# A change to a kernel

A Trainium2 kernel in raw Bass. Each change is traced through the code before it is run; then its result is given, and at the end why.

## The inputs

From the reference program:

~~~python
D_MODEL = 1024
BATCH = 1
SEQ = 256
DEPTH = 2
MEM_LEN = 256
EPS = 1e-6
Q_BLOCK = 128
A_HEADS = 8
A_QK_DIM = 64
A_V_DIM = 2 * A_QK_DIM
A_WIDTH = A_HEADS * A_V_DIM
B_WIDTH = D_MODEL // 2
CONV_W = 3
C_HEADS = 12
C_DIM = 128
C_WIDTH = C_HEADS * C_DIM
X_HEADS = 4
X_DIM = 128
X_WIDTH = X_HEADS * X_DIM
EVEN_MIX = A_WIDTH + B_WIDTH + X_WIDTH
ODD_MIX = C_WIDTH + X_WIDTH
EVEN_IN = 4 * A_WIDTH + 4 * B_WIDTH + 2 * X_WIDTH
ODD_IN = 4 * C_WIDTH + C_HEADS + 2 * X_WIDTH
DEPTH_2 = 1
GRID_W = 64
CTX_LEN = 256
HEAD_DIM = 64
ATTN_HEADS = 8
ATTN_KV_HEADS = 2
GQA_GROUP = ATTN_HEADS // ATTN_KV_HEADS
RET_HEADS = 8
ATTN_WIDTH = ATTN_HEADS * HEAD_DIM
KV_WIDTH = ATTN_KV_HEADS * HEAD_DIM
RET_WIDTH = RET_HEADS * HEAD_DIM
MIX_WIDTH = ATTN_WIDTH + RET_WIDTH
IN_PROJ_WIDTH = ATTN_WIDTH + 2 * KV_WIDTH + 4 * RET_WIDTH
FFN_HIDDEN = -(-8 * D_MODEL // (3 * 256)) * 256
N_MOD = 6
QBLOCK = 128
RET_CHUNK = 128
ROPE_BASE = 10000.0
ATTN_SCALE = HEAD_DIM ** -0.5
def setup_inputs(seed=0):
    out = dict(first_inputs(seed))
    for name, value in second_inputs(seed + 1).items():
        if name != "x":
            out[name + "_2"] = value
    return out
def setup_inputs(seed=0):
    import zlib
    import numpy as np
    out = dict(_drawn_inputs(seed))
    spreads = {}
    factors = {'e_norm_g': 3.112,
     'e_a_q_norm_g': 8.0,
     'e_a_k_norm_g': 8.0,
     'e_a_out_norm_g': 7.789,
     'e_b_conv_b': 8.0,
     'e_x_q_norm_g': 8.0,
     'e_x_k_norm_g': 8.0,
     'e_mem_norm_g': 8.0,
     'o_norm_g': 8.0,
     'o_c_q_norm_g': 8.0,
     'o_c_k_norm_g': 8.0,
     'o_x_q_norm_g': 8.0,
     'o_x_k_norm_g': 8.0,
     'o_mem_norm_g': 8.0,
     'g_post_mix_2': 200.0,
     'g_pre_ffn_2': 86.31,
     'g_post_ffn_2': 190.879,
     'q_norm_g_2': 64.0,
     'k_norm_g_2': 64.0,
     'ctx_2': 3.382,
     'c_ctx_2': 3.86,
     'b_mod_2': 8.0,
     'g_pre_mix_2': 8.0,
     'ret_decay_fwd_2': 8.0,
     'ret_decay_bwd_2': 8.0}
    for name, (base, spread) in spreads.items():
        noise = np.random.default_rng([zlib.crc32(name.encode()), seed]).standard_normal(out[name].shape)
        drawn = base * np.exp(spread * noise) if base else spread * noise
        out[name] = __import__('jax').numpy.asarray(drawn.astype(out[name].dtype))
    for name, factor in factors.items():
        out[name] = (out[name] * factor).astype(out[name].dtype)
    return out
~~~

## The kernel

This version passes the check below. Parts that the changes do not touch are left out, as marked.

~~~python
import math
from contextlib import ExitStack
import numpy as np
import concourse.bass as bass
from concourse import mybir
F32 = mybir.dt.float32
F32R = mybir.dt.float32r
ACT = mybir.ActivationFunctionType
ALU = mybir.AluOpType
AX = mybir.AxisListType
P = 128
D = 1024
T = 256
NT = T // P
KT = D // P
CW = 512
SUBK = 2
RAWK = 4
RAW_SLOTS, SPLIT_SLOTS, LEAD = 3, 4, 3
EPS = 1e-6
LAM_INIT = 0.8 - 0.6 * math.exp(-0.3 * 0)
FFN = 2816
EVEN_Y, ODD_Y, MIX_Y = 2048, 2048, 1024
# ... lines 24 to 27 left out
CONST = {}
def constants():
# ... lines 30 to 37 left out
    pos = np.arange(T).reshape(NT, P).T.astype(np.float32)
    parts["expo"] = np.concatenate([pos + 1, T - pos, T - 1 - pos, pos], axis=1)
    at, out = 0, []
# ... lines 41 to 44 left out
    first = np.concatenate(out, axis=1)
# ... lines 46 to 54 left out
    cc = np.concatenate([c, c], axis=1).reshape(NT, P, 64).transpose(1, 0, 2).reshape(P, -1)
    ss = np.concatenate([-s, s], axis=1).reshape(NT, P, 64).transpose(1, 0, 2).reshape(P, -1)
    return first, ret, np.ascontiguousarray(np.concatenate([cc, ss], axis=1))
class Step:
    def __init__(self, kind, panel=None, sub=None, h=None, src=None, dst=None, waits=(), xn=None, ready=None,
                 key=None, scale=None, bias=None, half=None, tile=None, gs=None, c=None, h_evac=None, gate=None,
# ... lines 61 to 67 stand in the diff
        self.tile, self.gs, self.c, self.h_evac, self.gate = tile, gs, c, h_evac, gate
        self.gate_tile, self.tiles, self.prev_s, self.part = gate_tile, tiles, prev_s, part
        self.what, self.after, self.rows, self.chunk, self.u, self.ctx = what, after, rows, chunk, u, ctx
# ... lines 71 to 77 stand in the diff
class Sub:
    def __init__(self, i, panel, k0, nk, first, last, waits):
        self.i, self.panel, self.k0, self.nk, self.waits = i, panel, k0, nk, waits
        self.first, self.last = first, last
class Load:
    def __init__(self, i, w, row, nk, col, ncols, read):
        self.i, self.w, self.row, self.nk, self.col, self.ncols, self.read = i, w, row, nk, col, ncols, read
class Head:
    def __init__(self, type, g, j, tile, ready, gain=None, rows=None, part=0, base=0, kT_sb=None):
        self.type, self.g, self.j, self.tile, self.ready = type, g, j, tile, ready
        self.gain, self.rows, self.part, self.base, self.kT_sb = gain, rows, part, base, kT_sb
class Plan:
    def __init__(self):
        self.steps = []
        self.count = {}
# ... lines 93 to 95 left out
        self.src = {}
        self.tile_ready = {}
        self.later = {}
        self.pos = 0
# ... lines 100 to 102 left out
        self.pending = {}
    def tick(self, st, *names):
        for n in names:
            self.count[n] = self.count.get(n, 0) + 1
            st.on[n] = self.count[n]
    def step(self, kind, **kw):
        st = Step(kind, **kw)
        self.steps.append(st)
        return st
    def uses(self, st, bank, by):
        st.free[bank] = self.busy.get(bank)
        self.busy[bank] = (by, st.on[by])
    def next_acc(self, st, by):
        st.acc = self.acc_uses % 2
        st.free["acc"] = self.busy.get(("acc", st.acc))
        self.busy[("acc", st.acc)] = (by, st.on[by])
        self.acc_uses += 1
    def panel(self, w, col, ncols, src, evac, orient="tok", kts=KT, opened=False, order=None, **kw):
        pan = Panel(w, col, ncols, src, orient, kts)
        ev = Step("evac_" + evac, panel=pan, **kw)
        ticks = {"norm": ("sq_ready", "ms_ready", "rstd_ready", "qk_evac"), "copy": ("v_evac",),
                 "gate": ("tanh_ready", "gate_ready"), "conv_h": ("v_evac",), "conv_c": ("conv_u",),
                 "conv_b": ("v_evac",), "conv_z": ("tanh_ready", "gate_ready"),
                 "resid": ("resid_done",), "forget": ("forget_in",),
# ... lines 127 to 133 stand in the diff
                 "mix": "v_evac", "ffa": "gate_ready", "ffb": "ytmp_ready"}
        pan.ev, pan.ticks, pan.frees = ev, ticks[evac], frees[evac]
        pan.acc = self.acc_uses % 2
        pan.free_acc = self.busy.get(("acc", pan.acc))
        self.acc_uses += 1
        pan.done = 0
        if not opened:
            for a, b in order or [(0, kts)]:
                self.parts(pan, a, b)
        return ev
    def parts(self, pan, first, end):
        for k0 in range(first, end, SUBK):
            nk = min(SUBK, end - k0)
            first = pan.done == 0
            pan.done += nk
            waits = []
            if first:
                waits += [pan.free_acc] if pan.free_acc else []
            if pan.src in self.src:
                waits.append(("rt_lo", self.src[pan.src] - (k0 < 4)))
            if pan.src == "y":
                waits.append(("y_ready", max(self.tile_ready[k] for k in range(k0, k0 + nk))))
            sub = Sub(len(self.subs), pan, k0, nk, first, pan.done == pan.kts, waits)
            self.subs.append(sub)
            self.steps.append(Step("sub", sub=sub))
            if sub.last:
                ev = pan.ev
                ev.done, ev.acc = len(self.subs), pan.acc
# ... lines 162 to 168 stand in the diff
                if ev.kind in ("evac_gate", "evac_conv_z"):
                    for k in range(ev.tile, ev.tile + pan.ncols // P):
                        self.gated[k] = ev.on["gate_ready"]
                if ev.dst:
                    assert not self.pending.get(ev.dst[0]), ev.dst
                if ev.kind == "evac_ffb":
                    for k in ev.tiles:
                        self.tile_ready[k] = ev.on["y_ready"]
            self.run_due(self.pos)
            self.pos += 1
    def at(self, pos, make, rank=0):
        self.later.setdefault(max(pos, self.pos), []).append((rank, len(self.steps), make))
# ... lines 181 to 186 left out
    def norm_rows(self, src, dst, *waits):
        st = self.step("rows_norm", src=src, dst=dst, waits=waits)
# ... lines 189 to 191 left out
    def transposed(self, xn, ready, key, scale, bias=None):
# ... lines 193 to 199 left out
        self.src[key] = st.on["rt_lo"]
# ... lines 201 to 203 left out
        self.pending[h.g] = self.pending.get(h.g, 0) + 1
        kind = h.type
# ... lines 206 to 221 left out
        def f3(part=0):
# ... lines 223 to 240 left out
                self.tile_ready[h.tile] = h.f4.on["y_ready"]
# ... lines 242 to 245 left out
                self.tile_ready[h.tile] = h.f4.on["y_ready"]
# ... lines 247 to 252 left out
            self.tile_ready[h.tile] = h.f5.on["y_ready"]
        def due(at, make, rank=0):
# ... lines 255 to 282 left out
    def load(self, what, after=0, rows=0):
        st = self.step("load", what=what, after=after, rows=rows)
        self.tick(st, "loaded_" + what)
        return st
    def mod(self, pos, chunk, ctx=False, gate=False):
        pos = max(pos, self.pos) + max(pos, self.pos) % 2
# ... lines 289 to 308 left out
def make_plan(stop=None):
    pl = Plan()
    def heads(kind, g, evs, base, n, tile0, gap=4, **kw):
        ready = [(s, e.on[s]) for e in evs for s in ("qk_evac", "v_evac") if s in e.on]
# ... lines 313 to 317 left out
    st = pl.norm_rows("g0", "g0", ("loaded_x0", 16), ("loaded_x1", 16))
    pl.transposed("g0", st.on["rows_ready"], "x", ROW["e_norm"])
    pl.step("setup_gains")
    W = "e_w_in"
# ... lines 322 to 347 left out
    ev = pl.panel(W, 5632, CW, "x", "conv_z", "col", tile=8)
    st = pl.step("conv", gate=ev.on["gate_ready"], v_evac=pl.count["v_evac"])
    pl.tick(st, "ytmp_ready", "yhi_ready", "y_ready")
    for k in range(8, 12):
        pl.tile_ready[k] = st.on["y_ready"]
# ... lines 353 to 358 left out
    st = pl.norm_rows("h", "gates", *pl.residual())
# ... lines 360 to 362 left out
    pl.tile_ready = {}
    W = "o_w_in"
    pl.panel(W, 6144, 12, "x", "forget")
    st = pl.step("forget_sum")
# ... lines 367 to 402 left out
    V = "w_in_2"
    pl.panel(V, 512, 256, "side", "ctxkv")
    outs = [pl.panel("o_w_out", c * CW, CW, "y", "resid", kts=ODD_Y // P, c=c, opened=True) for c in range(2)]
    for c, a, e in ((0, 12, 16), (0, 0, 8), (1, 12, 16), (0, 8, 12), (1, 0, 12)):
        pl.parts(outs[c].panel, a, e)
    assert not any(pl.pending.values())
    if stop == 2:
        pl.flush()
        pl.step("store")
        return finish(pl)
    pl.load("ret", after=pl.count["o_ps"])
    st = pl.norm_rows("h", "gates", *pl.residual())
# ... lines 415 to 420 stand in the diff
        st = pl.step("ctx_state", v_evac=v_evac)
# ... lines 422 to 447 stand in the diff
    for k in (4, 6):
        for o in outs:
# ... lines 450 to 459 stand in the diff
    pl.load("post_ffn", after=pl.count["o_ps"])
    st = pl.norm_rows("h", "gates", *pl.residual())
    pl.step("mod_cols", which="ffn", mod_sb=pl.count["mod_sb"])
    pl.transposed("gates", st.on["rows_ready"], "x", "ffn_A", "ffn_B")
    pl.mod(pl.mod(pl.pos + 8, 10, gate=True), 11, gate=True)
    for j in range(0, FFN, CW):
        n = min(CW, FFN - j)
        slot = (j // CW) % 2
        a = pl.panel("w_ffn_in", j, n, "x", "ffa", "col", tile=4 * slot)
# ... lines 469 to 479 stand in the diff
    ready = [("rope_done", rq[1].on["rope_done"]), ("v_evac", rq[2].on["v_evac"])]
    qfb = {}
    decay, score, out = {}, {}, {}
    def ret_q():
        st = pl.step("ret_q", rope_done=pl.count["rope_done"])
        pl.tick(st, "qfb_ready")
        qfb["ready"] = st.on["qfb_ready"]
    def ret_decay(h):
        st = decay[h] = pl.step("ret_decay", h=h)
        st.am_read = score[h - 2].on["am_ready"] if h >= 2 else 0
# ... lines 490 to 513 left out
    def ret_norm(half):
        st = pl.step("ret_norm", half=half, ret_sb=pl.count["ret_sb"], gate_ready=pl.gated[4])
# ... lines 516 to 520 left out
            pl.tile_ready[k] = st.on["y_ready"]
# ... lines 522 to 530 left out
    for st in steps:
# ... lines 532 to 543 left out
        elif st.kind in ("scores", "evac_rope", "evac_normrope") or (st.kind == "pv" and st.h.type == "A"):
# ... lines 545 to 555 left out
    for st in pl.steps:
# ... lines 557 to 567 left out
    for st in out:
# ... lines 569 to 583 left out
    pl.steps, pl.raws = out, raws
# ... lines 585 to 594 left out
def program(nc, w, out, stop=None):
    first_c, ret_c, rope_c = constants()
    pl = make_plan(stop)
    ctx = ExitStack()
    with ctx:
        place = [(nc.sbuf_base + 31) // 32 * 32]
        def sb(name, shape, dtype=F32, at=None):
            off = place[0] if at is None else at
            t = nc.alloc_sbuf_tensor_at(name, shape, dtype, offset=off)
            if at is None:
                place[0] += (int(np.prod(shape[1:])) * 4 + 31) // 32 * 32
            return t
# ... lines 607 to 616 left out
        g0, g1 = sb("g0", [P, 3072]), sb("g1", [P, 3072])
        gates = sb("gates", [P, 16, T])
        h_res = sb("h_res", [P, NT, D])
# ... lines 620 to 623 left out
        scr = sb("scr", [P, 1024])
# ... lines 625 to 631 left out
        cst = sb("cst", [P, nfirst])
        rows1, rows2 = macc[:, 0, 0:P], macc[0:9, 0, P:2 * P]
        cols = sb("cols", [P, P + 9])
        gain = {n: sb("gain_" + n, [P, 1]) for n in ("A", "ex", "C", "ox", "aon")}
        neglam = sb("neglam", [P, 1])
        lam_rows = ptb[:, 0:256]
        scol = sb("scol", [P, 16])
        modc = sb("modc", [P, 2, 48])
# ... lines 640 to 645 stand in the diff
        fx, fe, logf = sb("fx", [P, NT, 12]), sb("fe", [P, NT, 12]), sb("logf", [P, NT, 12])
        cumq = sb("cumq", [P, NT, 12])
        cumT = macc[0:12, 1, 0:T]
        dec = sb("dec", [P, 4, NT, 8])
        assert place[0] <= nc.sbuf_usable_end, place[0] - nc.sbuf_usable_end
        scratch = nc.dram_tensor("cum_scratch", (12, T), F32, kind="Internal").ap()
        groups = {"g0": g0, "g1": g1, "g2": g2}
        def grp(name, part):
            return groups[name][:, part * 1024:(part + 1) * 1024]
        def const(name, a=0, b=None):
            at, n = CONST[name]
# ... lines 657 to 660 left out
        rows_of = {"g0": g0[:, 0:2048].rearrange("p (t d) -> p t d", t=NT), "h": h_res[:, :, :],
# ... lines 662 to 678 left out
        mixed = g0[:, 0:2048].rearrange("p (t d) -> p t d", t=NT)
        post_gain = (g0[:, 2048:3072], g1[:, 0:1024])
        acc = ctx.enter_context(nc.psum_tensor("acc", [P, 4, CW], F32))
        spsum = ctx.enter_context(nc.psum_tensor("spsum", [P, 2, CW], F32))
        tp = ctx.enter_context(nc.psum_tensor("tp", [P, CW], F32))
        opsum = ctx.enter_context(nc.psum_tensor("opsum", [P, CW], F32))
        S = {n: ctx.enter_context(nc.semaphore(n)) for n in SEMS}
        def acc2(a, n=CW):
            return acc[:, 2 * a:2 * a + 2, 0:n]
# ... lines 688 to 709 left out
        def _(sp):
            for t in range(NT):
                sp.dma_start(rows_of["g0"][:, t, :], w["x"][0, t * P:(t + 1) * P, :]).then_inc(S[f"loaded_x{t}"], 16)
            for r in pl.raws:
                if r.i >= RAW_SLOTS:
                    sem, n = pl.raws[r.i - RAW_SLOTS].read
                    sp.wait_ge(S[sem], n)
# ... lines 717 to 726 stand in the diff
        def _(pe):
            mm, tr = nc.tensor.matmul, nc.tensor.transpose
            def wait(pair):
                if pair:
                    pe.wait_ge(S[pair[0]], pair[1])
            def sub(st):
                s, pan = st.sub, st.sub.panel
                for pair in s.waits:
                    wait(pair)
# ... lines 736 to 758 left out
                last.then_inc(S["sub_done"], 1)
# ... lines 760 to 763 left out
            def rows_T(st):
                wait(st.free["acc"])
                pe.wait_ge(S["rows_ready"], st.ready)
# ... lines 767 to 772 left out
            def qkT_(st):
                h = st.h
                wait(st.free["tp"])
                for pair in h.ready:
                    wait(pair)
# ... lines 778 to 784 left out
            def scores(st):
                h = st.h
                pe.wait_ge(S["qkT_sb"], st.qkT_sb)
                for b in h.banks:
                    wait(st.free[b])
# ... lines 790 to 800 left out
                else:
                    p0 = h.part * 64
                    pe.wait_ge(S["kT_sb"], h.kT_sb)
# ... lines 804 to 807 left out
            def PT(st):
                h = st.h
                pe.wait_ge(S["p_ready"], st.p_ready)
                wait(st.free["tp"])
# ... lines 812 to 820 left out
            def pv(st):
                h = st.h
                pe.wait_ge(S["PT_sb"], st.PT_sb)
                wait(st.free["o"])
                for pair in h.ready:
                    wait(pair)
# ... lines 827 to 849 left out
            def mod_out(st):
                pe.wait_ge(S["mod_read"], st.mod_read)
                wait(st.free["tp" if st.gate else "o"])
# ... lines 853 to 861 left out
            def forget_sum(st):
                pe.wait_ge(S["logf_ready"], st.on["logf_ready"])
                wait(st.free["o"])
# ... lines 865 to 871 left out
            def ctx_state(st):
                pe.wait_ge(S["kfb_ready"], st.on["kfb_ready"])
                wait(st.free["o"])
# ... lines 875 to 880 left out
            def gqa_kT(st):
                for pair in st.ready:
                    wait(pair)
                wait(st.free["tp"])
                for i, k in enumerate((ctx_k[:, 0, :], ctx_k[:, 1, :], lat_k[:, 0, :], lat_k[:, 1, :])):
                    last = tr(tp[:, i * P:(i + 1) * P], k, ident)
                last.then_inc(S["kT_ps"], 1)
            def ret_T(st):
                wait(st.free["tp"])
                for pair in st.ready:
                    wait(pair)
                for i in (0, 1):
                    src = grp("g1", i).rearrange("p (t n) -> p t n", t=NT)
# ... lines 894 to 896 left out
            def ret_T2(st):
                wait(st.free["tp"])
# ... lines 899 to 903 left out
            def ret_scores(st):
                pe.wait_ge(S["qkT_sb"], st.qkT_sb)
                wait(st.free[f"s{st.h % 2}"])
# ... lines 907 to 911 left out
            def ret_pv(st):
                pe.wait_ge(S["am_ready"], st.am_ready)
                pe.wait_ge(S["qkT_sb"], st.qkT_sb)
                wait(st.free["o"])
# ... lines 916 to 922 left out
            def ret_norm(st):
                pe.wait_ge(S["rn_ready"], st.on["rn_ready"])
                wait(st.free["tp"])
# ... lines 926 to 938 left out
        def _(act):
# ... lines 940 to 945 left out
            act.dma_start(lam_rows, w["vec_all"][:, 0:256].to_broadcast([P, 256])).then_inc(S["loaded_first"], 16)
            act.dma_start(vecs[:, :], w["vec_all"][:, 256:284].to_broadcast([P, 28])).then_inc(S["loaded_first"], 16)
            act.dma_start(cst[:, n_id:nfirst], w["const_first"][:, n_id:nfirst]).then_inc(S["loaded_first"], 16)
            def wait(pair):
                if pair and pair[1] > 0:
                    act.wait_ge(S[pair[0]], pair[1])
            def link(ins):
                chain[0] += 1
                ins.then_inc(S["act_chain"], 1)
                act.wait_ge(S["act_chain"], chain[0])
# ... lines 956 to 964 stand in the diff
                    ins = f(scr[:, 0:x.shape[1]], x, ACT.Square, accum_out=stat(st, 0)[:, t:t + 1])
                    if t + 1 < len(parts):
                        link(ins)
                ins.then_inc(S["sq_ready"], 1)
            def setup_gains(st):
                act.wait_ge(S["lam_in"], 1)
                f(small[:, 2, 14:16], small[:, 2, 12:14], ACT.Exp).then_inc(S["lam_exp"], 1)
# ... lines 972 to 974 left out
            def split(st):
                s = st.sub
                raw_wait(act, s.raw)
                if s.i >= SPLIT_SLOTS:
                    act.wait_ge(S["sub_done"], s.i - SPLIT_SLOTS + 1)
                n = s.panel.ncols
# ... lines 981 to 990 stand in the diff
                    wait(("rt_ps", st.on["rt_ps"]))
                    c = scale_cols(st.scale)
                    for k in range(4):
                        last = f(hi[:, k, :], acct(st.acc)[:, k, :], ACT.Copy,
                                 scale=c[:, 4 * st.half + k:4 * st.half + k + 1])
                else:
                    wait(("rt_tmp", st.on["rt_tmp"]))
                    last = nc.scalar.copy(hi, scr[:, :].rearrange("p (k t) -> p k t", t=T))
                last.then_inc(S["rt_hi"], 1)
            def evac_norm(st):
                act.wait_ge(S["sub_done"], st.done)
                before_squares(st)
                f(scr[:, :].rearrange("p (t n) -> p t n", t=NT), acc2(st.acc), ACT.Square).then_inc(S["sq_ready"], 1)
            def evac_copy(st):
                act.wait_ge(S["sub_done"], st.done)
                nc.scalar.copy(grp(*st.dst).rearrange("p (t n) -> p t n", t=NT), acc2(st.acc)).then_inc(S["v_evac"], 1)
            def evac_gate(st):
                act.wait_ge(S["sub_done"], st.done)
                n = st.panel.ncols // P
                f(gates[:, st.tile:st.tile + n, :], acct(st.acc, n), ACT.Tanh, scale=0.5).then_inc(S["tanh_ready"], 1)
            def evac_conv_h(st):
                act.wait_ge(S["sub_done"], st.done)
                nc.scalar.copy(g2[:, 0:1024].rearrange("p (c t) -> p c t", t=T), acct(st.acc)).then_inc(S["v_evac"], 1)
            def evac_conv_b(st):
                act.wait_ge(S["sub_done"], st.done)
                nc.scalar.copy(g2[:, 1024:2048].rearrange("p (c t) -> p c t", t=T), acct(st.acc))\
                    .then_inc(S["v_evac"], 1)
            def conv(st):
                wait(("ytmp_ready", st.on["ytmp_ready"]))
                nc.scalar.copy(yhi[:, 8:12, :], g2[:, 2048:3072].rearrange("p (c t) -> p c t", t=T))\
                    .then_inc(S["yhi_ready"], 1)
# ... lines 1022 to 1037 left out
            def scores(st):
# ... lines 1039 to 1047 left out
                else:
                    wait(("PT_ps", st.prev_pt))
                    for t in range(NT):
                        src, dst = (spsum[:, h.n % 2, t * T:(t + 1) * T], pbuf[:, t * T:(t + 1) * T]) \
# ... lines 1052 to 1054 left out
            def PT(st):
                wait(("PT_ps", st.on["PT_ps"]))
                wait(("o_ps", st.prev_o))
                if st.h.type == "G":
                    dst, n = pt2[:, 2 * st.part:2 * st.part + 2, :], 512
                    nc.scalar.copy(dst, tp[:, :].rearrange("p (k t) -> p k t", t=T)).then_inc(S["PT_sb"], 1)
                    return
                n = 384 if st.h.type in "AC" else 512
                nc.scalar.copy(ptb[:, 0:n], tp[:, 0:n]).then_inc(S["PT_sb"], 1)
            def pv(st):
# ... lines 1065 to 1069 left out
                elif h.type == "G":
                    wait(("o_ps", st.on["o_ps"]))
                    b = h.base
                    nc.scalar.copy(yhi[b:b + 64, h.tile, :], opsum[b:b + 64, 0:T]).then_inc(S["yhi_ready"], 1)
                else:
                    wait(("ytmp_ready", st.on["ytmp_ready"]))
                    nc.scalar.copy(yhi[:, h.tile, :], ytmp[:, :]).then_inc(S["yhi_ready"], 1)
            def oT(st):
                wait(("ytmp_ready", st.on["ytmp_ready"]))
                nc.scalar.copy(yhi[:, st.h.tile, :], ytmp[:, :]).then_inc(S["yhi_ready"], 1)
# ... lines 1080 to 1088 left out
            def evac_kv(st):
                act.wait_ge(S["sub_done"], st.done)
                before_squares(st)
                f(scr[:, 0:256].rearrange("p (t n) -> p t n", t=NT), acc2(st.acc, P), ACT.Square)\
                    .then_inc(S["sq_ready"], 1)
                wait(("norm_mid", st.on["norm_mid"]))
                nc.scalar.copy(ctx_v if st.kind == "evac_ctxkv" else lat_v, acc2(st.acc, 2 * P)[:, :, P:2 * P])\
                    .then_inc(S["v_evac"], 1)
            def gqa_kT(st):
                wait(("kT_ps", 1))
                nc.scalar.copy(kT2[:, :], tp[:, :]).then_inc(S["kT_sb"], 1)
            def ret_T(st):
                wait(("qkT_ps", st.on["qkT_ps"]))
                wait(("s_ps", st.prev_s))
                nc.scalar.copy(qkT[:, :, :], tp[:, :].rearrange("p (a t) -> p a t", t=T)).then_inc(S["qkT_sb"], 1)
            def ret_T2(st):
                wait(("qkT_ps", st.on["qkT_ps"]))
                wait(("o_ps", st.prev_o))
                nc.scalar.copy(qfbT, tp[:, :].rearrange("p (a t) -> p a t", t=T)).then_inc(S["qkT_sb"], 1)
# ... lines 1108 to 1110 left out
            def ret_pv(st):
                wait(("o_ps", st.on["o_ps"]))
                nc.scalar.copy(ret[:, :, st.h * 64:(st.h + 1) * 64], opsum[:, 0:P].rearrange("p (t d) -> p t d", t=NT))\
                    .then_inc(S["ret_sb"], 1)
            def ret_norm(st):
                wait(("ret_mid", st.on["ret_mid"]))
                before_squares(st)
                f(scr[:, 0:512].rearrange("p (t n) -> p t n", t=NT), ret[:, :, st.half * T:(st.half + 1) * T],
                  ACT.Square).then_inc(S["sq_ready"], 1)
                wait(("ytmp_ready", st.on["ytmp_ready"]))
                k = 4 + 2 * st.half
                nc.scalar.copy(yhi[:, k:k + 2, :], scr[:, 0:512].rearrange("p (k t) -> p k t", t=T))\
# ... lines 1123 to 1133 stand in the diff
                nc.scalar.copy(y_part(st.tiles[0], n, 0), scr[:, 0:n * T].rearrange("p (k t) -> p k t", t=T))\
                    .then_inc(S["yhi_ready"], 1)
            does = {"setup_gains": setup_gains, "split": split, "rows_norm": rows_norm, "rows_T": rows_T,
                    "evac_norm": evac_norm, "evac_normrope": evac_norm, "evac_copy": evac_copy, "evac_gate": evac_gate,
                    "evac_conv_z": evac_gate, "evac_ffa": evac_gate, "evac_conv_h": evac_conv_h,
                    "evac_conv_b": evac_conv_b, "conv": conv, "forget_sum": forget_sum, "qkT": qkT_,
# ... lines 1140 to 1146 stand in the diff
        @block.vector
        def _(dve):
            tt, ts, stt = nc.vector.tensor_tensor, nc.vector.tensor_scalar, nc.vector.scalar_tensor_tensor
            chain = [0]
            def wait(pair):
                if pair and pair[1] > 0:
                    dve.wait_ge(S[pair[0]], pair[1])
            def link(ins):
                chain[0] += 1
# ... lines 1156 to 1162 stand in the diff
            def mean_rstd(st, n, size):
                mean(st, n, size)
                wait(("rstd_ready", st.on["rstd_ready"]))
            def late_half(st):
                does_late[st.first.kind](st.first)
# ... lines 1168 to 1170 left out
            def setup_gains(st):
# ... lines 1172 to 1175 left out
                nc.vector.tensor_reduce(small[:, 2, 12:14], prod, AX.X, ALU.add).then_inc(S["lam_in"], 1)
# ... lines 1177 to 1195 left out
            def rows_norm(st):
                wait(("sq_ready", st.on["sq_ready"]))
# ... lines 1198 to 1202 left out
            def rows_T(st):
# ... lines 1204 to 1216 left out
                wait(st.free["scr"])
# ... lines 1218 to 1223 left out
            def evac_norm(st):
                n, gs = 1024 // st.gs, st.gs
                wait(("sq_ready", st.on["sq_ready"]))
                link(nc.vector.tensor_reduce(stat(st, 0)[:, 0:n], heads_of(scr[:, :], n, gs), AX.X, ALU.add))
                mean(st, n, gs)
            def evac_norm_late(st):
                n, gs = 1024 // st.gs, st.gs
                wait(("rstd_ready", st.on["rstd_ready"]))
                tt(heads_of(grp(*st.dst), n, gs), acc2(st.acc).rearrange("p t (h d) -> p (t h) d", d=gs),
                   across(stat(st, 2)[:, 0:n], [P, n, gs]), ALU.mult).then_inc(S["qk_evac"], 1)
            def evac_gate(st):
                wait(("tanh_ready", st.on["tanh_ready"]))
                n = st.panel.ncols // P
                g = gates[:, st.tile:st.tile + n, :]
                stt(g, g, 1.0, acct(st.acc, n), ALU.add, ALU.mult).then_inc(S["gate_ready"], 1)
            def evac_conv_c(st):
                wait(("v_evac", st.h_evac))
                dve.wait_ge(S["sub_done"], st.done)
                u = g2[:, 0:1024].rearrange("p (c t) -> p c t", t=T)
                tt(u, u, acct(st.acc), ALU.mult).then_inc(S["conv_u"], 1)
# ... lines 1244 to 1258 left out
            def conv(st):
                bb, y = (g2[:, a:a + 1024].rearrange("p (c t) -> p c t", t=T) for a in (1024, 2048))
                wait(("taps_done", 1))
                wait(("v_evac", st.v_evac))
                link(tt(y, y, bb, ALU.mult))
                wait(("gate_ready", st.gate))
                stt(y, y, 0.5, gates[:, 8:12, :], ALU.mult, ALU.mult).then_inc(S["ytmp_ready"], 1)
                wait(("yhi_ready", st.on["yhi_ready"]))
                tt(ylo[:, 8:12, :], y, yhi[:, 8:12, :].bitcast(F32), ALU.subtract).then_inc(S["y_ready"], 1)
            def evac_resid(st):
                dve.wait_ge(S["sub_done"], st.done)
# ... lines 1270 to 1338 left out
                tt(ylo[:, tile, :], ytmp[:, :], yhi[:, tile, :].bitcast(F32), ALU.subtract).then_inc(S["y_ready"], 1)
# ... lines 1340 to 1369 left out
            def mod(st):
# ... lines 1371 to 1374 left out
                for k in range(st.part * half, st.part * half + half):
                    for v in range(2 if st.ctx else 1):
                        c = scol[:, 8 * v + RAWK * st.u + k:8 * v + RAWK * st.u + k + 1]
                        src = raw[:, st.raw.i % RAW_SLOTS, k, :]
                        if st.u == 0 and k == 0:
                            ins = ts(macc[:, v, :], src, c, None, ALU.mult)
                        else:
                            ins = stt(macc[:, v, :], src, c, macc[:, v, :], ALU.mult, ALU.add)
# ... lines 1383 to 1390 left out
            def mod_out(st):
                wait(("mod_ps", st.on["mod_ps"]))
                c = st.chunk
                if st.gate:
                    which = c >= 6
# ... lines 1396 to 1409 left out
            def rope_tables(st):
                dve.wait_ge(S["loaded_rope"], 16 * 3)
                base = ropes["ret"]
# ... lines 1413 to 1419 left out
            def evac_kv(st):
# ... lines 1421 to 1430 left out
                if ctx_side:
                    g = growb[:, 64:128].unsqueeze(1).to_broadcast([P, 4, 64])
                    tt(dst.rearrange("p t h d -> p (t h) d"), tmp.rearrange("p t h d -> p (t h) d"), g, ALU.mult)\
                        .then_inc(S["rope_done"], 1)
# ... lines 1435 to 1441 left out
                tt(dst, dst, tmp, ALU.add).then_inc(S["rope_done"], 1)
            def evac_rope(st):
                dve.wait_ge(S["sub_done"], st.done)
                wait(st.free["scr"])
                rope_tile(st, 0)
            def evac_rope_late(st):
                rope_tile(st, 1).then_inc(S["rope_done"], 1)
# ... lines 1449 to 1459 left out
            def evac_normrope(st):
                wait(("sq_ready", st.on["sq_ready"]))
                link(nc.vector.tensor_reduce(stat(st, 0)[:, 0:16], heads_of(scr[:, :], 16, 64), AX.X, ALU.add))
                mean(st, 16, 64)
            def evac_normrope_late(st):
                wait(("rstd_ready", st.on["rstd_ready"]))
                tt(heads_of(scr[:, :], 16, 64), acc2(st.acc).rearrange("p t (h d) -> p (t h) d", d=64),
                   across(stat(st, 2)[:, 0:16], [P, 16, 64]), ALU.mult).then_inc(S["norm_mid"], 1)
# ... lines 1468 to 1478 left out
                last.then_inc(S["rope_done"], 1)
# ... lines 1480 to 1486 left out
            def decayed(dst, src, e, done):
# ... lines 1488 to 1491 left out
                last.then_inc(S[done], 1)
            def ctx_state(st):
                wait(("dec_exp", 1))
                wait(("v_evac", st.v_evac))
                decayed(kfb, grp("g2", 0), 2, "kfb_ready")
            def ret_q(st):
                wait(("state_ps", 1))
                wait(("rope_done", st.rope_done))
                decayed(qfb, grp("g1", 0), 0, "qfb_ready")
            def ret_decay(st):
# ... lines 1502 to 1504 left out
                wait(("am_ready", st.am_read))
                link(ts(m, rett[:, 1, :], lg[:, 8 + h:9 + h], None, ALU.mult))
                stt(m, rett[:, 0, :], lg[:, h:h + 1], m, ALU.mult, ALU.add).then_inc(S["m_arg"], 1)
            def ret_scores(st):
# ... lines 1509 to 1511 left out
                tt(am[:, st.h % 2, :], spsum[:, st.h % 2, :], dmat[:, st.h % 2, :], ALU.mult)\
                    .then_inc(S["am_ready"], 1)
            def ret_norm(st):
# ... lines 1515 to 1518 left out
                wait(("ret_sb", st.ret_sb))
# ... lines 1520 to 1522 left out
                wait(("sq_ready", st.on["sq_ready"]))
                link(nc.vector.tensor_reduce(mu, heads_of(scr[:, 0:512], 8, 64), AX.X, ALU.add))
                mean_rstd(st, 8, 64)
                tt(r, r, each(stat(st, 2)[:, 0:8]), ALU.mult).then_inc(S["rn_ready"], 1)
                wait(("rt_ps", st.on["rt_ps"]))
                z = scr[:, 0:512].rearrange("p (k t) -> p k t", t=T)
                wait(("gate_ready", st.gate_ready))
                k = 4 + 2 * st.half
                stt(z, tp[:, :].rearrange("p (k t) -> p k t", t=T), 0.5, gates[:, k:k + 2, :], ALU.mult, ALU.mult)\
# ... lines 1532 to 1546 stand in the diff
                n = len(st.tiles)
                z = scr[:, 0:n * T].rearrange("p (k t) -> p k t", t=T)
                wait(("gate_ready", st.gate))
                stt(z, gates[:, st.gate_tile:st.gate_tile + n, :], 0.5, acct(st.acc, n), ALU.mult, ALU.mult)\
                    .then_inc(S["ytmp_ready"], 1)
                wait(("yhi_ready", st.on["yhi_ready"]))
                tt(y_part(st.tiles[0], n, 1), z, y_part(st.tiles[0], n, 0).bitcast(F32), ALU.subtract)\
                    .then_inc(S["y_ready"], 1)
            does_late = {"evac_norm": evac_norm_late, "evac_rope": evac_rope_late,
                         "evac_normrope": evac_normrope_late, "scores": scores_late, "pv": pv_late}
            does = {"setup": setup, "setup_gains": setup_gains, "split": split, "rows_norm": rows_norm,
                    "rows_T": rows_T, "evac_norm": evac_norm, "evac_gate": evac_gate, "evac_conv_z": evac_gate, "evac_ffa": evac_gate,
                    "evac_conv_c": evac_conv_c, "conv_taps": conv_taps, "late_half": late_half, "conv": conv, "evac_resid": evac_resid,
                    "evac_forget": evac_forget, "forget_sum": forget_sum, "scores": scores, "pv": pv, "oT": oT,
                    "mod": mod, "mod_bias": mod_bias, "mod_out": mod_out, "mod_cols": mod_cols,
# ... lines 1562 to 1568 stand in the diff
        @block.gpsimd
        def _(pool):
            def wait(pair):
                if pair and pair[1] > 0:
                    pool.wait_ge(S[pair[0]], pair[1])
            groups_of = {"rows_norm": NT, "evac_norm": 16, "evac_normrope": 16, "evac_ctxkv": 4, "evac_latkv": 4,
# ... lines 1575 to 1581 stand in the diff
            def forget_sum(st):
                wait(("cum_sb2", 1))
                pool.dma_start(scratch, cumT).then_inc(S["cum_out"], 16)
            def forget_rows(st):
                wait(("s_rd", st.prev))
                wait(("cum_out", 16))
                pool.dma_start(negcum[:, :, :], scratch[4 * st.g:4 * st.g + 4, :].unsqueeze(0).to_broadcast([P, 4, T]))\
                    .then_inc(S["rows_in"], 16)
                wait(("rows_in", 16 * st.on["rows_in"]))
                for dst, src, name in ((negcum0[:, :, :], negcum[:, :, 0:P], "mask0"),
                                       (negcum[:, :, P:T], negcum[:, :, P:T], "mask1")):
                    nc.gpsimd.affine_select(out=dst, in_=src, pattern=[[0, 4], [-1, P]], compare_op=ALU.is_ge,
                                            fill=BIG, base=0, channel_multiplier=1).then_inc(S[name], 1)
            def load(st):
# ... lines 1596 to 1598 left out
                if st.what == "x":
                    pool.dma_start(h_res[:, :, :], w["x"].rearrange("b (t p) d -> p (b t) d", p=P)).then_inc(s, 16)
                elif st.what == "ctx":
                    pool.dma_start(rows_of["g2"], w["ctx_2"].rearrange("b (t p) d -> p (b t) d", p=P)).then_inc(s, 16)
                elif st.what == "rope":
                    pool.dma_start(g2[:, 2048:2304], w["const_rope"]).then_inc(s, 16)
                    pool.dma_start(growb[:, 0:64], w["q_norm_g_2"].to_broadcast([P, 64])).then_inc(s, 16)
                    pool.dma_start(growb[:, 64:128], w["k_norm_g_2"].to_broadcast([P, 64])).then_inc(s, 16)
# ... lines 1607 to 1661 left out
    named.update(const_first=first_c, const_ret=ret_c, const_rope=rope_c)
# ... lines 1663 to 1671 left out
~~~

## The check

Each version is built for the chip and then run in the instruction-level simulator with its race detector on. The run must end, and the outputs must be finite and agree with the reference within bounds. A version can fail by a data race, a semaphore race, a deadlock, NaN or inf, wrong values, a read of memory that it has not written, or a refusal by the build. The simulator fills memory that was never written with NaN and refuses most reads of bytes that still belong to an earlier tile.

## Change 1, to the kernel above

~~~diff
--- before.py
+++ after.py
@@ -61,7 +61,7 @@
                  gate_tile=None, tiles=None, prev_s=None, part=None, what=None, after=0, rows=0, chunk=None,
                  u=None, ctx=None, prev=None, mod_read=None, bias_done=None, which=None, mod_sb=None,
                  v_evac=None, g=None, rope_done=None, qfb=None, prev_o=None, qkT_sb=None, m_ready=None,
-                 am_ready=None, ret_sb=None, gate_ready=None, first=None):
+                 am_ready=None, ret_sb=None, gate_ready=None, first=None, sq_ready=None):
         self.kind, self.on, self.free = kind, {}, {}
         self.panel, self.sub, self.h, self.src, self.dst, self.waits = panel, sub, h, src, dst, waits
         self.xn, self.ready, self.key, self.scale, self.bias, self.half = xn, ready, key, scale, bias, half
@@ -71,7 +71,7 @@
         self.prev, self.mod_read, self.bias_done, self.which, self.mod_sb = prev, mod_read, bias_done, which, mod_sb
         self.v_evac, self.g, self.rope_done, self.qfb, self.prev_o = v_evac, g, rope_done, qfb, prev_o
         self.qkT_sb, self.m_ready, self.am_ready, self.ret_sb = qkT_sb, m_ready, am_ready, ret_sb
-        self.gate_ready, self.first = gate_ready, first
+        self.gate_ready, self.first, self.sq_ready = gate_ready, first, sq_ready
 class Panel:
     def __init__(self, w, col, ncols, src, orient, kts):
         self.w, self.col, self.ncols, self.src, self.orient, self.kts = w, col, ncols, src, orient, kts
@@ -127,7 +127,7 @@
                  "rope": ("rope_done",), "normrope": ("sq_ready", "ms_ready", "rstd_ready", "norm_mid", "rope_done"),
                  "ctxkv": ("sq_ready", "ms_ready", "rstd_ready", "norm_mid", "v_evac", "rope_done"),
                  "latkv": ("sq_ready", "ms_ready", "rstd_ready", "norm_mid", "v_evac", "rope_done"),
-                 "mix": ("v_evac",), "ffa": ("tanh_ready", "gate_ready"), "ffb": ("ytmp_ready", "yhi_ready", "y_ready")}
+                 "mix": ("sq_ready", "sq_ready", "v_evac", "v_evac"), "ffa": ("tanh_ready", "gate_ready"), "ffb": ("ytmp_ready", "yhi_ready", "y_ready")}
         frees = {"norm": "qk_evac", "copy": "v_evac", "gate": "gate_ready", "conv_h": "v_evac", "conv_c": "conv_u",
                  "conv_b": "v_evac", "conv_z": "gate_ready", "resid": "resid_done", "forget": "forget_in",
                  "rope": "rope_done", "normrope": "norm_mid", "ctxkv": "v_evac", "latkv": "v_evac",
@@ -162,7 +162,8 @@
                 self.tick(ev, *pan.ticks)
                 self.busy[("acc", pan.acc)] = (pan.frees, ev.on[pan.frees])
                 scr_by = {"evac_norm": "ms_ready", "evac_rope": "rope_done", "evac_normrope": "rope_done",
-                          "evac_ctxkv": "rope_done", "evac_latkv": "rope_done", "evac_ffb": "y_ready"}.get(ev.kind)
+                          "evac_ctxkv": "rope_done", "evac_latkv": "rope_done", "evac_ffb": "y_ready",
+                          "evac_mix": "sq_ready"}.get(ev.kind)
                 if scr_by:
                     self.uses(ev, "scr", scr_by)
                 self.steps.append(ev)
@@ -415,6 +416,8 @@
     pl.step("decays")
     pl.panel(V, 1280, CW, "side", "copy", dst=("g2", 0))
     pl.transposed("gates", st.on["rows_ready"], "x", "mix_A", "mix_B")
+    pl.tile_ready = {}
+    q = pl.panel(V, 0, CW, "x", "normrope")
     pl.panel(V, 1792, CW, "side", "copy", dst=("g2", 1))
     v_evac = pl.count["v_evac"]
     def ctx_state():
@@ -422,26 +425,26 @@
         pl.tick(st, "kfb_ready", "state_ps", "state_sb")
         pl.uses(st, "o", "state_sb")
     pl.at(pl.pos + 2, ctx_state)
-    pl.tile_ready = {}
-    q = pl.panel(V, 0, CW, "x", "normrope")
     lat = pl.panel(V, 512, 256, "x", "latkv")
-    st = pl.step("gqa_kT", ready=[("rope_done", lat.on["rope_done"])])
-    pl.tick(st, "kT_ps", "kT_sb")
-    pl.uses(st, "tp", "kT_sb")
+    def gqa_kT():
+        st = pl.step("gqa_kT", ready=[("rope_done", lat.on["rope_done"])])
+        pl.tick(st, "kT_ps", "kT_sb")
+        pl.uses(st, "tp", "kT_sb")
+    pl.at(pl.pos + 1, gqa_kT)
     ready = [("rope_done", q.on["rope_done"]), ("v_evac", lat.on["v_evac"])]
     gqa = []
     for j in range(4):
         for part in range(2):
             hd = part * 4 + j
-            gqa.append(Head("G", "g0", j, hd // 2, ready, part=part, base=(hd % 2) * 64, kT_sb=st.on["kT_sb"]))
+            gqa.append(Head("G", "g0", j, hd // 2, ready, part=part, base=(hd % 2) * 64, kT_sb=1))
     pl.grouped(gqa, pl.pos + 2)
     rq = [pl.panel(V, 768, CW, "x", "rope", dst=("g1", 0)),
           pl.panel(V, 1280, CW, "x", "rope", dst=("g1", 1)),
           pl.panel(V, 1792, CW, "x", "copy", dst=("g1", 2))]
-    assert not pl.pending["g0"]
     retention(pl, rq, pl.pos)
     pl.panel(V, 2304, CW, "x", "gate", "col", tile=4)
-    outs = [pl.panel("w_out_2", c * CW, CW, "y", "mix", kts=MIX_Y // P, c=c, opened=True) for c in range(2)]
+    outs = [pl.panel("w_out_2", c * CW, CW, "y", "mix", kts=MIX_Y // P, c=c, which=0, mod_sb=pl.count["mod_sb"],
+                     opened=True) for c in range(2)]
     for o in outs:
         pl.parts(o.panel, 0, 4)
     pl.flush()
@@ -450,10 +453,8 @@
             pl.parts(o.panel, k, k + 2)
     assert set(pl.chunks) == set(range(10))
     pl.tile_ready = {}
-    st = pl.step("post", which=0, mod_sb=pl.count["mod_sb"])
-    pl.tick(st, "sq_ready", "ms_ready", "rstd_ready", "post_done")
-    pl.uses(st, "scr", "sq_ready")
-    st.v_evac = pl.count["v_evac"]
+    st = pl.step("post", sq_ready=pl.count["sq_ready"], v_evac=pl.count["v_evac"])
+    pl.tick(st, "ms_ready", "rstd_ready", "post_done", "post_done")
     if stop == 3:
         pl.step("store")
         return finish(pl)
@@ -469,11 +470,9 @@
         pl.panel("w_ffn_in", FFN + j, n, "x", "ffb", "col", gate_tile=4 * slot, gate=a.on["gate_ready"],
                  tiles=list(range(j // P, (j + n) // P)))
     for c in range(2):
-        pl.panel("w_ffn_out", c * CW, CW, "y", "mix", kts=FFN // P, c=c)
-    st = pl.step("post", which=1, mod_sb=pl.count["mod_sb"])
-    pl.tick(st, "sq_ready", "ms_ready", "rstd_ready", "post_done")
-    pl.uses(st, "scr", "sq_ready")
-    st.v_evac = pl.count["v_evac"]
+        pl.panel("w_ffn_out", c * CW, CW, "y", "mix", kts=FFN // P, c=c, which=1, mod_sb=pl.count["mod_sb"])
+    st = pl.step("post", sq_ready=pl.count["sq_ready"], v_evac=pl.count["v_evac"])
+    pl.tick(st, "ms_ready", "rstd_ready", "post_done", "post_done")
     pl.step("store")
     return finish(pl)
 def retention(pl, rq, pos):
@@ -640,6 +639,7 @@
         mcol = {n: sb("mc_" + n, [P, 8]) for n in ("mix_A", "ctx_A", "ffn_A")}
         small = sb("small", [P, 9, 16])
         half_neg = sb("half_neg", [P, 16])
+        mixsq = sb("mixsq", [P, 2, NT])
         nmx, rsum, rinv = sb("nmx", [P, 4]), sb("rsum", [P, 4]), sb("rinv", [P, 4])
         vecs = sb("vecs", [P, 28])
         fbb, lg = vecs[:, 0:12], vecs[:, 12:28]
@@ -717,10 +717,11 @@
                 src = w[r.w][r.row:r.row + r.nk * P, r.col:r.col + r.ncols].rearrange("(k p) n -> p k n", p=P)
                 sp.dma_start(raw[:, r.i % RAW_SLOTS, 0:r.nk, 0:r.ncols], src)\
                     .then_inc(S[f"raw_loaded{r.i % RAW_SLOTS}"], 16)
-            sp.wait_ge(S["resid_done" if stop in (1, 2) else "post_done"],
-                       pl.count["resid_done" if stop in (1, 2) else "post_done"])
-            sp.dma_start(out.rearrange("b (t p) d -> p (b t) d", p=P), h_res[:, :, :]).then_inc(S["stored"], 16)
-            sp.wait_ge(S["stored"], 16)
+            name = "resid_done" if stop in (1, 2) else "post_done"
+            for t in range(NT):
+                sp.wait_ge(S[name], pl.count[name] - (t == 0 and name == "post_done"))
+                sp.dma_start(out[0, t * P:(t + 1) * P, :], h_res[:, t, :]).then_inc(S["stored"], 16)
+            sp.wait_ge(S["stored"], 16 * NT)
         def raw_wait(eng, r):
             eng.wait_ge(S[f"raw_loaded{r.i % RAW_SLOTS}"], 16 * (r.i // RAW_SLOTS + 1))
         @block.tensor
@@ -956,9 +957,9 @@
             def raises(ins, st, name):
                 ins.then_inc(S[name], 1)
             def stat(st, i):
-                return small[:, 3 * (st.on["sq_ready"] % 3) + i, :]
+                return small[:, 3 * (st.on["rstd_ready"] % 3) + i, :]
             def before_squares(st):
-                wait(("ms_ready", st.on["sq_ready"] - 1))
+                wait(("ms_ready", st.on["ms_ready"] - 1))
                 wait(st.free["scr"])
             def squares(st, parts):
                 for t, x in enumerate(parts):
@@ -981,10 +982,15 @@
                 nc.scalar.copy(whi[:, s.i % SPLIT_SLOTS, 0:s.nk, 0:n],
                                raw[:, s.raw.i % RAW_SLOTS, s.koff:s.koff + s.nk, 0:n]).then_inc(S["hi_ready"], 1)
             def rows_norm(st):
-                for pair in st.waits:
-                    wait(pair)
                 before_squares(st)
-                squares(st, [rows_of[st.src][:, t, :] for t in range(NT)])
+                for t in range(NT):
+                    for name, value in st.waits:
+                        if name != f"loaded_x{1 - t}":
+                            wait((name, value - (name == "post_done" and t == 0)))
+                    ins = f(scr[:, :], rows_of[st.src][:, t, :], ACT.Square, accum_out=stat(st, 0)[:, t:t + 1])
+                    if t == 0:
+                        link(ins)
+                ins.then_inc(S["sq_ready"], 1)
             def rows_T(st):
                 hi = (xhi if st.key == "x" else shi)[:, 4 * st.half:4 * st.half + 4, :]
                 if st.bias is None:
@@ -1123,11 +1129,13 @@
                     .then_inc(S["yhi_ready"], 1)
             def evac_mix(st):
                 act.wait_ge(S["sub_done"], st.done)
-                nc.scalar.copy(mixed[:, :, st.c * CW:(st.c + 1) * CW], acc2(st.acc)).then_inc(S["v_evac"], 1)
-            def post(st):
-                before_squares(st)
-                wait(("v_evac", st.v_evac))
-                squares(st, [mixed[:, t, :] for t in range(NT)])
+                wait(st.free["scr"])
+                f(scr[:, 0:CW], acc2(st.acc)[:, 0, :], ACT.Square, accum_out=mixsq[:, st.c, 0:1])\
+                    .then_inc(S["sq_ready"], 1)
+                wait(("v_evac", st.on["v_evac"] - 1))
+                wait(("sq_ready", st.on["sq_ready"] - 1))
+                f(scr[:, 0:CW], acc2(st.acc)[:, 1, :], ACT.Square, accum_out=mixsq[:, st.c, 1:2])\
+                    .then_inc(S["sq_ready"], 1)
             def evac_ffb(st):
                 wait(("ytmp_ready", st.on["ytmp_ready"]))
                 n = len(st.tiles)
@@ -1140,7 +1148,7 @@
                     "scores": scores, "PT": PT, "pv": pv, "oT": oT, "decays": decays, "ctx_state": ctx_state,
                     "evac_ctxkv": evac_kv, "evac_latkv": evac_kv, "gqa_kT": gqa_kT, "ret_T": ret_T,
                     "ret_T2": ret_T2, "ret_decay": ret_decay, "ret_pv": ret_pv, "ret_norm": ret_norm,
-                    "evac_mix": evac_mix, "post": post, "evac_ffb": evac_ffb}
+                    "evac_mix": evac_mix, "evac_ffb": evac_ffb}
             for st in pl.steps:
                 if st.kind in does:
                     does[st.kind](st)
@@ -1156,7 +1164,7 @@
                 ins.then_inc(S["dve_chain"], 1)
                 dve.wait_ge(S["dve_chain"], chain[0])
             def stat(st, i):
-                return small[:, 3 * (st.on["sq_ready"] % 3) + i, :]
+                return small[:, 3 * (st.on["rstd_ready"] % 3) + i, :]
             def mean(st, n, size):
                 ts(stat(st, 1)[:, 0:n], stat(st, 0)[:, 0:n], 1.0 / size, EPS, ALU.mult, ALU.add)\
                     .then_inc(S["ms_ready"], 1)
@@ -1532,15 +1540,21 @@
                     .then_inc(S["ytmp_ready"], 1)
                 wait(("yhi_ready", st.on["yhi_ready"]))
                 tt(ylo[:, k:k + 2, :], z, yhi[:, k:k + 2, :].bitcast(F32), ALU.subtract).then_inc(S["y_ready"], 1)
+            def evac_mix(st):
+                dve.wait_ge(S["sub_done"], st.done)
+                wait(("mod_sb", st.mod_sb))
+                c = slice(st.c * CW, (st.c + 1) * CW)
+                tt(mixed[:, 1, c], acc2(st.acc)[:, 1, :], post_gain[st.which][:, c], ALU.mult).then_inc(S["v_evac"], 1)
+                wait(("sq_ready", st.on["sq_ready"] - 1))
+                tt(mixed[:, 0, c], acc2(st.acc)[:, 0, :], post_gain[st.which][:, c], ALU.mult).then_inc(S["v_evac"], 1)
             def post(st):
-                wait(("sq_ready", st.on["sq_ready"]))
+                wait(("sq_ready", st.sq_ready))
+                link(tt(stat(st, 0)[:, 0:NT], mixsq[:, 0, :], mixsq[:, 1, :], ALU.add))
                 mean_rstd(st, NT, D)
-                wait(("mod_sb", st.mod_sb))
+                wait(("v_evac", st.v_evac))
                 for t in range(NT):
-                    last = stt(mixed[:, t, :], mixed[:, t, :], stat(st, 2)[:, t:t + 1], post_gain[st.which],
-                               ALU.mult, ALU.mult)
-                link(last)
-                tt(h_res[:, :, :], h_res[:, :, :], mixed, ALU.add).then_inc(S["post_done"], 1)
+                    stt(h_res[:, t, :], mixed[:, t, :], stat(st, 2)[:, t:t + 1], h_res[:, t, :],
+                        ALU.mult, ALU.add).then_inc(S["post_done"], 1)
             def evac_ffb(st):
                 dve.wait_ge(S["sub_done"], st.done)
                 wait(st.free["scr"])
@@ -1562,7 +1576,7 @@
                     "rope_tables": rope_tables, "evac_ctxkv": evac_kv, "evac_latkv": evac_kv,
                     "evac_rope": evac_rope, "evac_normrope": evac_normrope, "decays": decays,
                     "ctx_state": ctx_state, "ret_q": ret_q, "ret_decay": ret_decay, "ret_scores": ret_scores,
-                    "ret_norm": ret_norm, "post": post, "evac_ffb": evac_ffb}
+                    "ret_norm": ret_norm, "evac_mix": evac_mix, "post": post, "evac_ffb": evac_ffb}
             for st in pl.steps:
                 if st.kind in does:
                     does[st.kind](st)
@@ -1575,7 +1589,7 @@
                          "pv": NT, "ret_norm": 8, "post": NT}
             def rstd(st):
                 n = 1024 // st.gs if st.kind == "evac_norm" else groups_of[st.kind]
-                i = 3 * (st.on["sq_ready"] % 3)
+                i = 3 * (st.on["rstd_ready"] % 3)
                 wait(("ms_ready", st.on["ms_ready"]))
                 nc.gpsimd.tensor_tensor(small[:, i + 2, 0:n], small[:, i + 1, 0:n],
                                         half_neg[:, 0:n], ALU.pow).then_inc(S["rstd_ready"], 1)
~~~

### Trace

1. The diff, hunk by hunk.
   - `Step` gains `sq_ready`.
   - The ticks of "mix" become two `sq_ready` and two `v_evac`. `scr_by` gains `evac_mix`, released by `sq_ready`.
   - The q panel (`normrope`) and `pl.tile_ready = {}` move ahead of the second g2 copy.
   - `gqa_kT` is deferred to `pl.pos + 1`, heads take `kT_sb=1`, and an assert on `pending["g0"]` goes.
   - The mix panels take `which` and `mod_sb`. `post` loses its `sq_ready` tick and its scr use, and ticks `post_done` twice.
   - `mixsq` [P,2,2] is new in SBUF.
   - The store becomes two DMAs on `stored`.
   - `stat` and Pool's index use `rstd_ready`; `before_squares` uses `ms_ready`.
   - `rows_norm` waits per row tile.
   - `evac_mix` is shared by ScalarE (squares) and VectorE (gain multiply); `post` becomes an add and two `stt`.

2. Counters. `tick` runs once per name, so a mix panel entered at `sq_ready`=s, `v_evac`=v ends with `on` = s+2 and v+2. For c=0, ScalarE increments to s+1 and s+2, and VectorE to v+1 and v+2. For c=1 they reach s+4 and v+4. `post` captures `pl.count`, so s+4 and v+4. Every count promised is met by an increment.

3. Does any bank see two engines? For c=0 ScalarE squares `acc2(st.acc)[:, 0, :]` (bank 2a) while VectorE multiplies bank 2a+1. ScalarE then waits `v_evac` at v+1 before bank 2a+1, and VectorE waits `sq_ready` at s+1 before bank 2a. Each crossing waits on completion of the other engine's read. The Trainium skill's PSUM page makes even read against read in one bank and quadrant a collision, and these two waits prevent it. They form no cycle, since both first halves need only `sub_done`, scr and `mod_sb`.

4. Bank release is still `"mix": "v_evac"`, so v+2 does not cover ScalarE's second square, which may still be reading bank 2a+1. Can TensorE reuse that bank on v+2? c=0 and c=1 hold alternate acc pairs, and no panel follows before `post`. The next acc user after mix 0 is `transposed`, whose PE side has `pe.wait_ge(S["rows_ready"], st.ready)`. Those rows come after `post_done`, and `post` waited `sq_ready` at s+4. After the FFN mix nothing uses acc. The release count alone is too weak, but this chain closes it in both places.

5. scr. c=0 waits `st.free["scr"]`, the previous user's release (`ret_norm`, or `y_ready` of `evac_ffb`). The second square waits `sq_ready` s+1, which orders the overwrite of scr on the same engine. c=1 waits s+2. The following `rows_norm` calls `before_squares`, which waits the scr release. scr values from mix are never read; only `accum_out` matters.

6. mixsq. All four columns [c, t] are written by ScalarE before `post` adds `mixsq[:, 0, :]` and `mixsq[:, 1, :]`. The sum goes to `stat(st, 0)` under `link`, then `mean` reads it. The FFN mix rewrites mixsq long after `post_done`, which `rows_norm` on ScalarE waited for. The tensor takes 16 bytes rounded to 32. A full SBUF total cannot be formed from the printed lines.

7. Slots. Previously sq, ms and rstd counts were equal. Now `sq_ready` runs ahead by 4 per mix pair while `post` adds none, so indexing by `sq_ready` would break. All three printed `stat` index sites (ScalarE, VectorE, Pool) use `rstd_ready`, and `before_squares` uses `ms_ready` - 1. After the first mix only `rows_norm` and `post` use these slots. They agree.

8. `v_evac` is now incremented by two engines. Could a ScalarE copy's count be met by a VectorE increment? The mix `sub_done` needs every y tile. Those depend on the GQA and retention products, which consume the latent V and the g1 copies, so all earlier ScalarE `v_evac` increments and their waiters precede v+1. In the FFN there are no ScalarE `v_evac` increments.

9. `post`. `mixed` already holds x·gain; the `stt` gives mixed·rstd + h_res, the same product as before. It waits `rstd_ready` and `v_evac` v+4, so VectorE's own writes of `mixed` are complete. The t=0 and t=1 rows are disjoint, with `post_done` going 1, 2 and later 3, 4. The squares are of the raw accumulator, before gain, as earlier. VectorE's `tt` takes one PSUM and one SBUF input, which is legal.

10. `rows_norm`. With `post_done` 2, t=0 waits 1 and t=1 waits 2. At the start t=0 skips `loaded_x1`, and t=1 skips `loaded_x0` and waits `loaded_x1`. The two squares share scr and are separated by `link`. What `residual()` returns is left out; a zero value less one is filtered by `pair[1] > 0`.

11. Store. Final count 4: t=0 waits 3, t=1 waits 4. The only wait on `stored` is the full 32, so the partial-count hazard of two DMAs on one semaphore does not arise.

12. q moved. Its subs wait `rt_lo` of "x". Its scr use chains after the transpose and before lat. `v_evac` is captured after the g2 part 1 copy as before, so `ctx_state` still waits for both copies. lat takes q's acc pair and waits `norm_mid`. Could VectorE block in `ctx_state` before q's late half? It waits for `v_evac` of the copy panel, which TensorE issues before lat and which needs the other acc pair, so no cycle appears.

13. `gqa_kT` at pos+1 precedes the heads due at pos+2. The kernel has a single `kT_sb` increment, so 1 is its count. Its tp use is registered when it is made, and lat's `rope_done` covers the earlier context keys. Heads start at the same offset after lat as before. The dropped assert emits no instruction.

14. Gain reads. `mod_sb` is now captured when `outs` are created, before `flush()`. Could gate chunks 4 and 5 be made later? No `pl.mod` call is printed between the "ret" load and `outs`; the calls sit in lines left out, so their positions are not visible. If they are due earlier, as for the columns that `mod_cols` needs, the wait is exact. In the FFN, chunk 10 starts at pos+8 and chunk 11 after it, while the twelve input panels span 48 positions, so that capture includes them.

15. Weighing. No printed line yields a fault. The riskiest new access is the pair of engines reading one acc pair, closed by the crossed `v_evac` and `sq_ready` waits, with the late second square closed by `post` waiting `st.sq_ready`. The remaining doubt is the early `mod_sb` capture, which would show as a data race on `post_gain[0]`. The forecast is a pass.

Verdict before the run: it passes the check (chance of passing: 73 in 100).

### Result

The version passed the check.

## Why change 1 passed

A near version failed with a data race:

~~~text
PsumBankConflict: PSUM bank conflict (core 0): DVE READ(acc) and the earlier Activation READ(acc) both use PSUM bank 0, partitions 0-31, and nothing orders them: the earlier instruction is Activation instruction #586 and engine DVE is only synchronized with Activation instructions through #585.
Prior Instruction I-8280 : ACT Activation wait:S[y_ready]>=39 out=[dt.float32@scr_69_set:[[1024, 128], [1, 512]], dt.float32@mixsq_90_set:[[4, 128], [1, 1]]] in=[dt.float32@acc_set:[[2048, 128], [1, 512]], 0, 1, 0] func=ActivationFunctionType.Square  update:S[act_chain]++1
[cut]
~~~

From that version to this one (the hunks that bear on the fault; one other is left out):

~~~diff
--- before.py
+++ after.py
@@ -128,5 +128,5 @@
                  "ctxkv": ("sq_ready", "ms_ready", "rstd_ready", "norm_mid", "v_evac", "rope_done"),
                  "latkv": ("sq_ready", "ms_ready", "rstd_ready", "norm_mid", "v_evac", "rope_done"),
-                 "mix": ("sq_ready", "v_evac"), "ffa": ("tanh_ready", "gate_ready"), "ffb": ("ytmp_ready", "yhi_ready", "y_ready")}
+                 "mix": ("sq_ready", "sq_ready", "v_evac", "v_evac"), "ffa": ("tanh_ready", "gate_ready"), "ffb": ("ytmp_ready", "yhi_ready", "y_ready")}
         frees = {"norm": "qk_evac", "copy": "v_evac", "gate": "gate_ready", "conv_h": "v_evac", "conv_c": "conv_u",
                  "conv_b": "v_evac", "conv_z": "gate_ready", "resid": "resid_done", "forget": "forget_in",
@@ -1130,9 +1131,10 @@
                 act.wait_ge(S["sub_done"], st.done)
                 wait(st.free["scr"])
-                for t in range(NT):
-                    ins = f(scr[:, 0:CW], acc2(st.acc)[:, t, :], ACT.Square, accum_out=mixsq[:, st.c, t:t + 1])
-                    if t == 0:
-                        link(ins)
-                ins.then_inc(S["sq_ready"], 1)
+                f(scr[:, 0:CW], acc2(st.acc)[:, 0, :], ACT.Square, accum_out=mixsq[:, st.c, 0:1])\
+                    .then_inc(S["sq_ready"], 1)
+                wait(("v_evac", st.on["v_evac"] - 1))
+                wait(("sq_ready", st.on["sq_ready"] - 1))
+                f(scr[:, 0:CW], acc2(st.acc)[:, 1, :], ACT.Square, accum_out=mixsq[:, st.c, 1:2])\
+                    .then_inc(S["sq_ready"], 1)
             def evac_ffb(st):
                 wait(("ytmp_ready", st.on["ytmp_ready"]))
@@ -1542,6 +1544,8 @@
                 dve.wait_ge(S["sub_done"], st.done)
                 wait(("mod_sb", st.mod_sb))
-                g = post_gain[st.which][:, st.c * CW:(st.c + 1) * CW].unsqueeze(1).to_broadcast([P, NT, CW])
-                tt(mixed[:, :, st.c * CW:(st.c + 1) * CW], acc2(st.acc), g, ALU.mult).then_inc(S["v_evac"], 1)
+                c = slice(st.c * CW, (st.c + 1) * CW)
+                tt(mixed[:, 1, c], acc2(st.acc)[:, 1, :], post_gain[st.which][:, c], ALU.mult).then_inc(S["v_evac"], 1)
+                wait(("sq_ready", st.on["sq_ready"] - 1))
+                tt(mixed[:, 0, c], acc2(st.acc)[:, 0, :], post_gain[st.which][:, c], ALU.mult).then_inc(S["v_evac"], 1)
             def post(st):
                 wait(("sq_ready", st.sq_ready))
~~~

The change could most easily have broken in the new `evac_mix`, where ScalarE squares one acc pair while VectorE multiplies out of it. The rule comes from the Trainium skill's PSUM page, and the message agrees: two engines may not use one bank and quadrant together, reads against reads included.

In the near version both engines held back on `sub_done` for the panel, but nothing ordered them against each other. ScalarE squared `acc2(st.acc)[:, t, :]` for t = 0, 1, and one VectorE `tt` read all of `acc2(st.acc)`. The prior instruction I-8280 is a `Square` into `scr` and `mixsq` that updates `act_chain`. That makes it the `t == 0` square, the one passed to `link`. The VectorE instruction is cut from the message; it is likely that `tt`.

The passing version starts the engines on different banks: ScalarE on index 0, VectorE on index 1. Each crosses only after the other's read has completed, through `wait(("v_evac", st.on["v_evac"] - 1))` on ScalarE and `wait(("sq_ready", st.on["sq_ready"] - 1))` on VectorE. The doubled ticks for "mix" make those midpoints s+1 and v+1. Neither first half waits on the other, so no cycle forms.

The trace in hindsight. The forecast was right. Step 3 decided it, and step 4 closed the early bank release on `v_evac`. Step 7 is off: "`sq_ready` runs ahead by 4 per mix pair while `post` adds none". The pair adds 4 to `sq_ready` while `post` adds 1 each to `ms_ready` and `rstd_ready`, so the lead grows by 3 per pair. Indexing by `rstd_ready` holds either way. Step 14's first-mix capture of `mod_sb` rested on left-out lines, as did what `residual()` returns in step 10. The pass settles both for this build in the simulator only; the chip was not run.

To carry over. When one evacuation is split across ScalarE and VectorE, check that their reads of each PSUM bank are ordered, since two reads conflict too. Check also that the midpoint semaphore values match the doubled ticks and that neither first half waits on the other engine's part of the same evacuation.
